# A change to a kernel

A Trainium2 kernel in raw Bass. Each change is traced through the code before it is run; then its result is given, and at the end why.

## The inputs

From the reference program:

~~~python
D_MODEL = 2048
BATCH = 1
SEQ = 256
DEPTH = 2
N_EVEN = (DEPTH + 1) // 2
N_ODD = DEPTH // 2
N_MEM = 256
ROPE_THETA = 500000.0
ROT_FRAC = 4
EPS = 1e-6
Q_BLOCK = 128
MLA_HEADS = 8
MLA_Q_RANK = 512
MLA_KV_RANK = 256
MLA_NOPE = 128
MLA_ROPE = 64
MLA_V = 128
MOBA_HEADS = 8
MOBA_DH = 128
MOBA_BLOCK = 256
MOBA_TOPK = 3
MOBA_QCHUNK = 32
SWA_HEADS = 16
SWA_KV_HEADS = 2
SWA_DH = 64
SWA_WINDOW = 128
DIL_HEADS = 6
DIL_DH = 128
DIL_PATTERNS = ((128, 1), (512, 4), (2048, 16))
MEM_HEADS = 4
MEM_DH = 128
MEMQ_W = MEM_HEADS * MEM_DH
EVEN_VW = MLA_HEADS * MLA_V + MOBA_HEADS * MOBA_DH + MEMQ_W
EVEN_SPLITS = (MLA_Q_RANK, MLA_KV_RANK, MLA_ROPE, 3 * MOBA_HEADS * MOBA_DH, MEMQ_W, EVEN_VW)
EVEN_IN = sum(EVEN_SPLITS)
ODD_VW = SWA_HEADS * SWA_DH + DIL_HEADS * DIL_DH + MEMQ_W
ODD_SPLITS = ((SWA_HEADS + 2 * SWA_KV_HEADS) * SWA_DH, 3 * DIL_HEADS * DIL_DH, MEMQ_W, ODD_VW)
ODD_IN = sum(ODD_SPLITS)
GRID_W = 64
CTX_LEN = 256
N_MIXERS = 2
N_LRU = (DEPTH + 1) // 2
def setup_inputs(seed=0):
    out = dict(first_inputs(seed))
    for name, value in second_inputs(seed + 1).items():
        if name != "x":
            out[name + "_2"] = value
    return out
def setup_inputs(seed=0):
    import zlib
    import numpy as np
    out = dict(_drawn_inputs(seed))
    spreads = {}
    factors = {'ev_norm_g': 8.0,
     'ev_q_norm_g': 8.0,
     'ev_kv_norm_g': 8.0,
     'ev_mem_norm_g': 8.0,
     'od_norm_g': 8.0,
     'od_sinks': 33.362,
     'od_mem_norm_g': 8.0,
     'final_norm_g': 2.807,
     'lru_conv_b_2': 3.117,
     'lru_gate_b_2': 25.695,
     'att_q_norm_2': 8.0,
     'att_k_norm_2': 8.0,
     'att_lambda_2': 6.981,
     'att_subln_2': 4.822}
    for name, (base, spread) in spreads.items():
        noise = np.random.default_rng([zlib.crc32(name.encode()), seed]).standard_normal(out[name].shape)
        drawn = base * np.exp(spread * noise) if base else spread * noise
        out[name] = __import__('jax').numpy.asarray(drawn.astype(out[name].dtype))
    for name, factor in factors.items():
        out[name] = (out[name] * factor).astype(out[name].dtype)
    return out
~~~

## The kernel

This version passes the check below. Parts that the changes do not touch are left out, as marked.

~~~python
import math
from contextlib import ExitStack
import numpy as np
import concourse.bass as bass
from concourse import mybir
F32 = mybir.dt.float32
F32R = mybir.dt.float32r
ACT = mybir.ActivationFunctionType
ALU = mybir.AluOpType
AX = mybir.AxisListType.X
P = 128
SEQ = 256
D = 2048
KT = D // P
TT = SEQ // P
EPS = 1e-6
NEG = -1e30
MLA_HEADS, MLA_QR, MLA_KVR, NOPE, ROPE, MLA_DV = 8, 512, 256, 128, 64, 128
MOBA_HEADS, DH = 8, 128
MEM_HEADS = 4
MEMW = MEM_HEADS * DH
EV_VW = MLA_HEADS * MLA_DV + MOBA_HEADS * DH + MEMW
EV_CKV = MLA_QR
EV_KPE = EV_CKV + MLA_KVR
# ... lines 25 to 34 left out
OD_QD = OD_VC + SWA_KV * SWA_DH
OD_KD = OD_QD + DIL_HEADS * DH
OD_VD = OD_KD + DIL_HEADS * DH
OD_QM = OD_VD + DIL_HEADS * DH
OD_GATE = OD_QM + MEMW
OD_VW = SWA_HEADS * SWA_DH + DIL_HEADS * DH + MEMW
OD_IN = OD_GATE + OD_VW
# ... lines 42 to 47 left out
CHUNK = 512
SLOTS = 4
UNIT = 2 * CHUNK
CONSTS = {}
def _lay_consts():
    at = 0
# ... lines 54 to 63 left out
        at, width = CONSTS[name]
# ... lines 65 to 100 left out
for _t, _tile in enumerate(VECTORS):
    _row = 0
    for _name, _, _n in _tile:
# ... lines 104 to 115 stand in the diff
    for _u in range(_n):
# ... lines 117 to 127 stand in the diff
        self.q, self.k, self.v, self.gate, self.y0 = q, k, v, gate, y0
        self.mask, self.scale = mask, scale
        self.mod_layer, self.mod_chunk0, self.mod0 = mod_layer, mod_chunk0, mod0
        self.mem, self.sink = mem, sink
EV_Y_B = MLA_HEADS
EV_Y_M = MLA_HEADS + MOBA_HEADS
OD_Y_D = SWA_HEADS * SWA_DH // P
OD_Y_M = OD_Y_D + DIL_HEADS
SC128, SC64 = DH ** -0.5, SWA_DH ** -0.5
MEM_EV = Heads("mem_ev", 0, 2, "plain", EV_QM, 0, MEMW, EV_GATE + EV_Y_M * P, EV_Y_M, None, SC128, 0, 0, 0, mem=0)
# ... lines 138 to 149 stand in the diff
    with ctx:
        def sb(name, shape, dtype=F32, owner=ctx):
            return owner.enter_context(nc.sbuf_tensor(name, shape, dtype))
        def sem(name):
            return ctx.enter_context(nc.semaphore(name))
        PS = ctx.enter_context(nc.psum_tensor("ps", [P, 8, CHUNK], F32))
        X = sb("x_res", [P, TT, D])
        CST = sb("consts", [P, NCONST_ALL])
        GT = sb("vectors_t", [P, VEC_COL[-1]])
        CS = sb("cond_t", [P, 4 * KT + P], F32R)
        MODT = sb("mod_t", [P, 2, 48, 2])
        BC = sb("bcast", [P, 272])
        ST = sb("stats", [P, 9, 4])
        HS = sb("head_stats", [P, 2, 16])
        SC = sb("scalars", [P, 512])
# ... lines 165 to 179 left out
        BUF = sb("second_block", [P, 17536])
        FTH = sb("features_hi", [P, KT, 2 * SEQ], F32R)
        FTL = sb("features_lo", [P, KT, 2 * SEQ], F32R)
        def const(name):
            at, width = CONSTS[name]
# ... lines 185 to 187 left out
        def vec(name, k=0, n=1):
            return GT[:, VEC_AT[name] + k:VEC_AT[name] + k + n]
        def at(v, i=None, per=0):
            return v if i is None else i * per + v
# ... lines 192 to 197 left out
        ident = const("ident")
        SUBG, QG, KG, SINK = BC[:, 0:128], BC[:, 128:192], BC[:, 192:256], BC[:, 256:272]
        MKV = MKVB[:].rearrange("p (l t c) -> p l t c", l=2, t=TT)
        HE = HB[:, 0:TT * EV_W].rearrange("p (t c) -> p t c", c=EV_W)
        HO = HB[:, 0:TT * OD_IN].rearrange("p (t c) -> p t c", c=OD_IN)
        MEMX = MEMB[:].rearrange("p (t d) -> p t d", t=TT)
        GR = GRB[:].rearrange("p (v c) -> p v c", c=P)
        HQ = AR[:, 0:TT * EV_LAT].rearrange("p (t c) -> p t c", c=EV_LAT)
        LV, LVP = AR[:, 2048:2304], AR[:, 2304:2432]
        COND = AR[:, 2432:2464].rearrange("p (k v) -> p k v", v=2)
# ... lines 208 to 213 stand in the diff
        KS = a_ks.rearrange("p (a t c) -> p a t c", a=2, t=TT)
        QKT = a_qkt.rearrange("p (a c) -> p a c", a=2)
        QRT = a_qrt.rearrange("p (a c) -> p a c", a=2)
# ... lines 217 to 223 stand in the diff
        FG = BUF[:, 12288:12288 + D]
        TMP_B = BUF[:, 14336:16384].rearrange("p (j c) -> p j c", j=4)
        YL = BUF[:, 0:KT * 2 * SEQ].rearrange("p (k s) -> p k s", s=2 * SEQ)
        l_xc, l_gw, l_ri, SG, l_hs, LAF, LWF = carve(BUF, 8192, (1024, 1024, 2048, 512, 1024, 1024, 1024))
        XC = l_xc.rearrange("p (b c s) -> p b c s", b=2, c=2)
        GW = l_gw.rearrange("p (b j d) -> p b j d", b=2, j=4)
# ... lines 230 to 238 left out
        SQX, SQL, SQC = (SC[:, j:j + 8].rearrange("p (t c) -> p t c", t=TT) for j in (72, 56, 64))
        MSC = SC[:, 440:504]
        G_LAT, G_CTX, G_ATT = BUF[:, 12288:14336], BUF[:, 14336:16384], BUF[:, 0:D]
        ONES = BUF[:, 17408:17536]
        def DIAG(j):
            first = (16384 if j < 8 else D) + (j % 2) * 512
            return BUF[:, first:first + 512].rearrange("p (k d) -> p k d", k=4)
        d_qk, d_v, d_g, d_y, d_qkt, d_e, d_pt, d_os = carve(BUF, 0, (3072, 2048, 1024, 4096, 3072, 2048, 1024, 1024))
        RQK = d_qk.rearrange("p (t c) -> p t c", t=6)
        RV = d_v.rearrange("p (t c) -> p t c", t=4)
        RG = d_g.rearrange("p (t c) -> p t c", t=2)
        DYT = d_y.rearrange("p (k s) -> p k s", s=SEQ)
# ... lines 251 to 257 left out
        DYH, DYL = FTH[:, :, 0:SEQ], FTL[:, :, 0:SEQ]
# ... lines 259 to 262 left out
        s_hi, s_lo, s_lop, s_wused = map(sem, ("weights_hi", "weights_lo_by_vector", "weights_lo_by_gpsimd", "weight_units_used"))
        s_vt, s_vec, s_cond, s_cs = map(sem, ("vectors_transposed", "vectors_ready", "cond_hi", "cond_ready"))
        s_sq, s_sqc, s_ms, s_rt, s_rs = map(sem, ("squares_summed", "chunk_squares_summed", "mean_square", "root_taken", "rstd_ready"))
        s_xn, s_xt, s_tmp, s_xh, s_xl = map(sem, ("rows_normalized", "rows_transposed", "features_scaled", "features_hi", "features_lo"))
        s_ge, s_rh, s_re = map(sem, ("chunk_evicted", "residual_gated", "residual_added"))
        s_rope, s_kpe, s_kpt = map(sem, ("rope_done", "kpe_transposed", "kpe_ready"))
# ... lines 269 to 273 left out
        s_mods, s_modt, s_modb, s_modd, s_msc = map(sem, ("mod_rows_ready", "mod_transposed", "mod_biased", "mod_ready", "mod_scale_ready"))
        s_dve = sem("vector_step")
        s_lam, s_exl, s_ltab, s_xf = map(sem, ("lru_decay_ready", "lru_exp_ready", "lru_table_ready", "x_final"))
        SQUARED = np.cumsum([2, 2, 4, 2, 2, 0, 2]).tolist()
# ... lines 278 to 281 left out
        s_yhi, s_ylo = map(sem, ("y_hi", "y_lo"))
# ... lines 283 to 297 left out
        def landed(U, i=None, per=0):
            return at(16 * (U // SLOTS + 1), i, 16 * per // SLOTS)
        def lo_made(U, i=None, per=0, turns=0):
# ... lines 301 to 305 left out
        def _(sp):
# ... lines 307 to 317 left out
            def unit(U, w, k0, nk, col, n, i=None, per=0):
                dst = RA[:, U % SLOTS, 0:nk * n].rearrange("p (k n) -> p k n", k=nk)
                cols = col if i is None else sp.snap(col)
                if U + per >= SLOTS:
                    sp.wait_ge(*lo_made(U + per - SLOTS, i, per, 1 if per else 0))
                src = w.rearrange("(k p) n -> p k n", p=P)[:, k0:k0 + nk, bass.ds(cols, n)]
                sp.dma_start(dst, src).then_inc(s_w[U % SLOTS], 16)
            def chunks(stage, w, col0, count, n=CHUNK, kt=KT, behind=None):
                per = -(-kt // 2)
                for c in range(count):
                    for u in range(per):
                        unit(UNIT0[stage] + c * per + u, w, u * 2, min(2, kt - u * 2), col0 + c * CHUNK, n)
                        if behind is not None and c * per + u == SLOTS - 1:
                            behind()
# ... lines 332 to 338 left out
            def rest_of_inputs():
                sp.dma_start(X[:], t["x"].rearrange("b (t p) d -> p (b t) d", p=P)).then_inc(s_x, 16)
# ... lines 341 to 349 left out
            chunks("uq", t["ev_w_uq"][0], 0, 3, kt=4)
            chunks("ukv", t["ev_w_ukv"][0], 0, 4, kt=2)
# ... lines 352 to 361 stand in the diff
            def lru_units(i):
                loop = i is not None
                for b in range(2):
                    n = sp.snap(i * 2 + b) if loop else b
                    for part in range(2):
                        for half in range(2):
                            U = UNIT0["lru_in"] + b * 4 + part * 2 + half
# ... lines 369 to 399 left out
        def _(pe):
            def split_ready(U, i=None, per=0):
                pe.wait_ge(*lo_made(U, i, per))
            def multiply(U, k0, nk, kt, n, tiles, x, i=None, per=0, hold=None):
                split_ready(U, i, per)
                wh, wl = (W[:, U % SLOTS, 0:nk * n].rearrange("p (k n) -> p k n", k=nk) for W in (WH, WL))
                for k in range(k0, k0 + nk):
                    for m, bank in tiles:
                        if hold is not None and k == k0 and m == hold[0]:
                            pe.wait_ge(*hold[1])
                        xh, xl = x(k, m)
                        for j, (a, w) in enumerate(((xh, wh), (xh, wl), (xl, wh))):
                            mm = pe.matmul(PS[:, bank, 0:n], a, w[:, k - k0, :], start=(k == 0 and j == 0), stop=(k == kt - 1 and j == 2))
                mm.then_inc(s_wused, 1)
# ... lines 414 to 417 left out
            def chunk(stage, c, kt, n, x, i=None, per=0, step=0):
                g = CHUNK0[stage] + c
                if g >= 2:
                    pe.wait_ge(s_ge, at(g - 1, i, step))
                product(stage, c, kt, n, [(m, 2 * (g % 2) + m) for m in range(TT)], x, i, per)
            def residual(stage, kt):
                for c in range(4):
                    if c >= 2:
                        pe.wait_ge(s_re, RES0[stage] + c - 1)
                    product(stage, c, kt, CHUNK, [(m, 2 * (c % 2) + m) for m in range(TT)], xt)
            def xt(k, m):
                cols = slice(k * SEQ + m * P, k * SEQ + (m + 1) * P)
                return ATH[:, cols], ATL[:, cols]
            fills = [0]
            def to_features(rows, first=0, count=8, before=None):
                for j in range(first, first + count):
                    q = fills[0]
                    if q >= 4:
                        pe.wait_ge(s_tmp, q - 3)
                    if before is not None:
                        before(j)
                    for k in range(2):
                        for tt in range(TT):
                            col = (k * TT + tt) * P
                            mm = pe.transpose(PS[:, 4 + q % 4, col:col + P], rows(tt, 2 * j + k), ident)
                    mm.then_inc(s_xt, 1)
                    fills[0] += 1
            def tiles_of(rows):
# ... lines 446 to 465 stand in the diff
                mod = "mod_" + h.name
                with pe.Fori(0, h.turns) as i:
                    n = lambda a, plus: i * 2 + (h.n0 + a + plus)
                    pair = h.kind == "swa"
                    for a in range(1 if pair else 2):
# ... lines 471 to 473 left out
                        for tt in range(TT):
                            mm = pe.transpose(PS[:, 2 + a, SEQ + tt * P:SEQ + (tt + 1) * P], KS[:, a, tt, :], ident)
                        if h.kind == "mla":
                            for tt in range(TT):
                                mm = pe.transpose(PS[0:ROPE, 6 + a, tt * P:(tt + 1) * P], QS[:, a, tt, NOPE:NOPE + ROPE], ident)
                        mm.then_inc(s_t1, 2 if pair else 1)
                    fill_mod(mod, range(0, 2), i)
                    for a in range(2):
# ... lines 482 to 486 left out
                        for tt in range(TT):
                            mla = h.kind == "mla"
                            mm = pe.matmul(PS[:, 6 + a, tt * SEQ:(tt + 1) * SEQ], qk[:, tt * P:(tt + 1) * P], qk[:, SEQ:2 * SEQ],
# ... lines 490 to 521 left out
                    for a in range(1 if pair else 2):
# ... lines 523 to 525 left out
                        mm.then_inc(s_yt, 2 if pair else 1)
# ... lines 527 to 530 left out
            for v, rows in enumerate(VEC_ROWS):
                mm = pe.transpose(PS[:, 0, v * P:v * P + rows], GR[0:rows, v, :], ident[0:rows, 0:rows])
            mm.then_inc(s_vt, 1)
# ... lines 534 to 550 left out
            to_features(tiles_of(X), 4, 4)
            chunk("mkv1", 1, KT, CHUNK, mem1)
# ... lines 553 to 573 stand in the diff
                chunk("ukv", c, 2, CHUNK, lambda k, m: xt(k + 4, m))
            pe.wait_ge(s_ge, CHUNK0["od_b"])
            head_loop(MLA)
            pe.wait_ge(s_ye, 20 + 2)
            pe.wait_ge(s_modd, SWA[0].mod0 + 1)
            residual("ev_out", EV_VW // P)
            def x_complete(stage):
                return lambda j: pe.wait_ge(s_re, RES0[stage] + j // 2 + 1)
            to_features(tiles_of(X), before=x_complete("ev_out"))
            features_ready()
# ... lines 584 to 595 stand in the diff
            pe.wait_ge(s_re, RES0["lru_out"])
            pe.wait_ge(s_xn, 1)
# ... lines 598 to 600 left out
            with pe.Fori(0, KT // 2) as i:
                for b in range(2):
                    n = lambda plus: i * 2 + (b + plus)
                    pe.wait_ge(s_xc, n(1))
                    for part in range(2):
                        if part:
                            pe.wait_ge(s_gs, n(1))
                        for half in range(2):
                            U = UNIT0["lru_in"] + b * 4 + part * 2 + half
                            split_ready(U, i, 8)
                            features_ready(0 if half else 4)
                            for k in range(8):
                                w = slice(k * P, (k + 1) * P)
                                kk = half * 8 + k
                                for j, (W, x) in enumerate(((WH, FTH), (WH, FTL), (WL, FTH))):
                                    mm = pe.matmul(PS[:, part * 2 + b, :], W[:, U % SLOTS, w], x[:, kk, :],
                                                   start=(kk == 0 and j == 0), stop=(kk == KT - 1 and j == 2))
                            mm.then_inc(s_wused, 1)
# ... lines 619 to 640 left out
            product("lru_out", 0, KT, CHUNK, all_tiles(0), lru_y)
# ... lines 642 to 645 left out
            product("lru_out", 1, KT, CHUNK, all_tiles(1), ft)
            for c in range(2, 4):
                pe.wait_ge(s_re, RES0["lru_out"] + c - 1)
                product("lru_out", c, KT, CHUNK, all_tiles(c), ft)
# ... lines 650 to 672 left out
                multiply(UNIT0["att_in"] + 32 + u, 2 * v, 2, KT, CHUNK, tiles, ft, i, 32, hold)
# ... lines 674 to 703 left out
            def weights_values(i, s):
# ... lines 705 to 708 left out
                for kt in range(4):
                    mm = pe.matmul(PS[:, 7, 0:P], DPT[:, s % 2, kt * P:(kt + 1) * P], RV[:, kt, j * P:(j + 1) * P],
                                   start=(kt == 0), stop=(kt == 3))
                mm.then_inc(s_e11, 1)
            def y_transposes(i, bank):
                pe.wait_ge(s_oy, i + 1)
                for j in range(4):
                    for tt in range(TT):
                        col = (j % 2 * TT + tt) * P
                        mm = pe.transpose(PS[:, bank + j // 2, col:col + P], OS[:, tt, j * P:(j + 1) * P], ident)
                mm.then_inc(s_dyt, 1)
# ... lines 720 to 731 left out
            to_features(tiles_of(XN), 0, 4)
            lat = fills[0] - 4
# ... lines 734 to 739 stand in the diff
                    pe.wait_ge(s_xn, 4)
                if u >= 4:
# ... lines 742 to 785 left out
        def _(act):
# ... lines 787 to 796 left out
            def his(stage, units, n=UNIT, i=None, per=0):
                for u in units:
                    hi(UNIT0[stage] + u, n, i, per)
            def squares(r, rows, junk):
                for j, row in enumerate(rows):
                    if SQUARED[r] - len(rows) + j:
                        act.wait_ge(s_sq, SQUARED[r] - len(rows) + j)
                    act.activation(junk[:, 0:row.shape[-1]], row, ACT.Square, accum_out=ST[:, r, j:j + 1]).then_inc(s_sq, 1)
            sums = [0]
            def chunk_squares(tiles, sums_of, c, junk):
                for tt in range(TT):
                    if sums[0]:
                        act.wait_ge(s_sqc, sums[0])
                    act.activation(junk, tiles[:, tt, c * CHUNK:(c + 1) * CHUNK], ACT.Square, accum_out=sums_of[:, tt, c:c + 1]).then_inc(s_sqc, 1)
                    sums[0] += 1
            def root(r, n):
                act.wait_ge(s_ms, r + 1)
                act.activation(ST[:, r, 0:n], ST[:, r, 0:n], ACT.Sqrt).then_inc(s_rt, 1)
            fills = [0]
            def scale_features(scale, shift, tmp, first=0, count=8):
                for j in range(first, first + count):
                    q = fills[0]
                    fills[0] += 1
                    act.wait_ge(s_xt, q + 1)
                    if q >= 4:
                        act.wait_ge(s_xl, q - 3)
                    for k in range(2):
                        ins = act.activation(tmp[:, q % 4, k * SEQ:(k + 1) * SEQ], PS[:, 4 + q % 4, k * SEQ:(k + 1) * SEQ], ACT.Identity,
                                             scale=scale(2 * j + k), bias=0.0 if shift is None else shift(2 * j + k))
                    ins.then_inc(s_tmp, 1)
            def evict(stage, c, dest, r, j0=0, n=CHUNK, silu=False, i=None, step=0):
                g = CHUNK0[stage] + c
                act.wait_ge(s_wused, at(multiplied(stage, c), i, 8 * step))
                for m in range(TT):
                    ins = act.activation(dest(m), PS[:, 2 * (g % 2) + m, 0:n], ACT.Silu if silu else ACT.Copy,
                                         scale=ST[:, r, j0 + m:j0 + m + 1])
                ins.then_inc(s_ge, 1)
# ... lines 834 to 903 left out
            narrow = 2 * (EV_LAT - EV_CKV)
# ... lines 905 to 910 left out
            def to_rows(H, c, i=None):
                return lambda m: H[:, m, c * CHUNK:(c + 1) * CHUNK] if i is None else H[:, m, bass.ds(i * 1024 + c * CHUNK, CHUNK)]
            def split_and_evict(stage, H, c, r, silu, i=None):
# ... lines 914 to 921 stand in the diff
                for c in range(7, 9):
# ... lines 923 to 934 stand in the diff
            uq = lambda c: (lambda m: HE[:, m, EV_QA + c * CHUNK:EV_QA + (c + 1) * CHUNK])
            ukv = lambda c: (lambda m: HE[:, m, EV_KVA + c * CHUNK:EV_KVA + (c + 1) * CHUNK])
# ... lines 937 to 949 left out
            act.wait_ge(s_re, RES0["od_out"])
# ... lines 951 to 954 left out
            with act.Fori(0, 4) as i:
                for c in range(2):
                    split_and_evict("od_b", HO, c, 3, False, i)
            with act.Fori(0, 1) as i:
# ... lines 959 to 968 stand in the diff
                head_loop(h)
# ... lines 970 to 977 stand in the diff
            root(4, 2)
            act.wait_ge(s_sq, SQUARED[4])
            for c, units in enumerate((range(18, 22), range(22, 31), range(31, 36))):
                his("od_out", units)
                act.wait_ge(s_re, RES0["od_out"] + c + 1)
                chunk_squares(X, SQX, c, BUF[:, 0:CHUNK])
            his("lru_in", range(0, 4))
            act.wait_ge(s_re, RES0["lru_out"])
# ... lines 986 to 992 left out
            for tt in range(TT):
                act.wait_ge(s_xf, tt + 1)
                if tt:
                    act.wait_ge(s_sq, SQUARED[6] - 1)
                act.activation(BUF[:, 0:D], X[:, tt, :], ACT.Square, accum_out=ST[:, 6, tt:tt + 1]).then_inc(s_sq, 1)
# ... lines 998 to 1001 left out
            def y_hi(first, count, dest, src):
                for k in range(first, first + count):
                    act.copy(dest[:, k, :], src[:, k, :]).then_inc(s_yhi, 1)
# ... lines 1005 to 1031 left out
            def gate_rows_out(dest, j, bank):
                act.wait_ge(s_gb, j + 1)
                act.copy(dest[:, j % 4 * CHUNK:(j % 4 + 1) * CHUNK], PS[:, bank, :]).then_inc(s_gbe, 1)
# ... lines 1035 to 1038 left out
            act.dma_start(CX, t["ctx_2"].rearrange("b (t p) d -> p (b t) d", p=P)).then_inc(s_cx2, 16)
# ... lines 1040 to 1043 left out
            def lru_squares(c):
                act.wait_ge(s_re, RES0["lru_out"] + c + 1)
                chunk_squares(X, SQL, c, BUF[:, 7680:8192])
                chunk_squares(CX, SQC, c, BUF[:, 7680:8192])
            for c in range(2, 4):
                his("lru_out", range(8 * c, 8 * c + 8))
# ... lines 1050 to 1057 stand in the diff
                for u in units:
                    hi(UNIT0["att_in"] + 32 + u if not isinstance(i, int) else UNIT0["att_in"] + 32 * (i + 1) + u, UNIT,
                       None if isinstance(i, int) else i, 32)
            def take_chunk(i, part, dest, tiles, bank, silu=False):
                act.wait_ge(s_wused, i * 32 + (UNIT0["att_in"] + 32 + 8 * part + 8))
# ... lines 1063 to 1065 left out
            def exponentials(i, s):
                act.wait_ge(s_e4, i * 8 + (s + 1))
                for c in range(2):
                    ins = act.activation(DE[:, s % 2, c, :], PS[:, 4 + c, :], ACT.Exp, bias=NM[:, s % 2, c:c + 1],
                                         accum_out=LS[:, s % 2, c:c + 1])
# ... lines 1071 to 1111 left out
            with act.Fori(0, GROUPS - 1) as i:
                exponentials(i, 0)
                for s in range(8):
# ... lines 1115 to 1117 left out
                        exponentials(i, s + 1)
                    att_hi(i, [2 * s + 5])
                    if s == 3:
# ... lines 1121 to 1128 stand in the diff
                if s < 7:
                    exponentials(last, s + 1)
                his("att_out", [j + 4 for j in OUT_FILL[s][1:]])
# ... lines 1132 to 1144 left out
        def _(dve):
# ... lines 1146 to 1150 left out
            def lo(U, n=UNIT, i=None, per=0):
                dve.wait_ge(s_hi, at(U + 1, i, per))
                dve.tensor_tensor(out=WL[:, U % SLOTS, 0:n], in0=RA[:, U % SLOTS, 0:n], in1=WH[:, U % SLOTS, 0:n].bitcast(F32),
                                  op=ALU.subtract).then_inc(s_lo, 1)
            def los(stage, units, n=UNIT, i=None, per=0):
                for u in units:
                    lo(UNIT0[stage] + u, n, i, per)
            def mean_square(r, widths):
                dve.wait_ge(s_sq, SQUARED[r])
                first = 0
                for n, width in widths:
                    ins = dve.tensor_scalar(ST[:, r, first:first + n], ST[:, r, first:first + n], 1.0 / width, EPS, ALU.mult, ALU.add)
                    first += n
                ins.then_inc(s_ms, 1)
# ... lines 1165 to 1168 left out
            def rstd(r, n):
                dve.wait_ge(s_rt, r + 1)
                dve.reciprocal(ST[:, r, 0:n], ST[:, r, 0:n]).then_inc(s_rs, 1)
            fills = [0]
            def split_features(dest_hi, dest_lo, tmp, first=0, count=8):
                for j in range(first, first + count):
                    q = fills[0]
                    fills[0] += 1
                    dve.wait_ge(s_tmp, q + 1)
# ... lines 1178 to 1182 left out
                    dve.tensor_tensor(out=dest_lo(j), in0=src, in1=h.bitcast(F32), op=ALU.subtract).then_inc(s_xl, 1)
            def rope(x, table, rot, heads):
# ... lines 1185 to 1196 left out
                dve.sem_inc(s_rope, 1)
            def residual_add(stage, c):
                dve.wait_ge(s_wused, multiplied(stage, c))
                for m in range(TT):
# ... lines 1201 to 1215 stand in the diff
            def head_loop(h):
                H = HE if h in EV_LOOPS else HO
                def modulation_lo(i, units):
                    for u in units:
                        U = UNIT0["mod_" + h.name] + u
# ... lines 1221 to 1341 left out
            los("ev_a", range(8, 16), 2 * (EV_LAT - EV_CKV))
            los("ev_b", range(8))
# ... lines 1344 to 1369 stand in the diff
                if c:
                    los("ev_out", range(10 * c, 10 * c + 4))
# ... lines 1372 to 1381 left out
            dve.wait_ge(s_ge, CHUNK0["od_b"] + 6)
            rope(lambda tt: HO[:, tt, 0:OD_VC].rearrange("p (h c) -> p h c", c=SWA_DH)[:, :, 0:16], "r16", 16, 18)
# ... lines 1384 to 1397 stand in the diff
                    j = 2 * l + w
                    dve.scalar_tensor_tensor(out=MSC[:, 16 * j:16 * j + 16], in0=MODT[:, l, KT:2 * KT, w], scalar=1.0,
                                             in1=vec("norm_g_2", 16 * l, 16), op0=ALU.add, op1=ALU.mult).then_inc(s_msc, 1)
            def normalized(dest, rows, r):
                dve.wait_ge(s_rs, r + 1)
# ... lines 1403 to 1409 stand in the diff
            los("od_out", range(18, 22))
            residual_add("od_out", 1)
# ... lines 1412 to 1432 left out
            def conv(n, b):
                dve.wait_ge(s_wused, n(0) * 4 + (UNIT0["lru_in"] + 2))
# ... lines 1435 to 1467 left out
            def y_lo(first, count, dest_hi, dest_lo, src, base):
                for k in range(first, first + count):
                    dve.wait_ge(s_yhi, base + k + 1)
                    dve.tensor_tensor(out=dest_lo[:, k, :], in0=src[:, k, :], in1=dest_hi[:, k, :].bitcast(F32),
                                      op=ALU.subtract).then_inc(s_ylo, 1)
# ... lines 1473 to 1492 left out
            def gate_diagonals(j, layer, w):
                if j >= 2:
                    dve.wait_ge(s_gb, j - 1)
# ... lines 1496 to 1504 stand in the diff
                for m in range(len(tiles)):
                    ins = dve.tensor_tensor(out=scratch[:, m * CHUNK:(m + 1) * CHUNK], in0=PS[:, bank + m, :], in1=gates[m][:, cols], op=ALU.mult)
                ins.then_inc(s_rh, 1)
                dve.wait_ge(s_rh, q + 1 - RES0["lru_out"])
                for m in range(len(tiles)):
# ... lines 1510 to 1518 stand in the diff
            for j in range(2, 8):
                gate_diagonals(j, 0, j // 4)
# ... lines 1521 to 1523 left out
            for c in range(2, 4):
                los("lru_out", range(8 * c, 8 * c + 4))
# ... lines 1526 to 1533 stand in the diff
            split_features(part(FTH, 1), part(FTL, 1), TMP_B)
            rstd(8, 2)
# ... lines 1536 to 1646 left out
                assert done[0] == PER_HEADS
                projections_behind(i, True)
# ... lines 1649 to 1656 stand in the diff
                    maxima(last, s + 1)
                    combine(last, s + 1, link)
# ... lines 1659 to 1684 left out
        def _(pool):
            def stage_heads(h):
                H = HE if h in EV_LOOPS else HO
                wq = NOPE + ROPE if h.kind == "mla" else P
                wk = NOPE + MLA_DV if h.kind == "mla" else P
                with pool.Fori(0, h.turns) as i:
# ... lines 1691 to 1703 left out
                    for u in range(8):
                        if LO_BY[UNIT0["mod_" + h.name] + u][0]:
                            weights_lo(UNIT0["mod_" + h.name] + u, i)
            def weights_lo(U, i=None):
# ... lines 1708 to 1723 stand in the diff
            def block_vectors(b, n):
                pool.tensor_copy(BV[:, b, :], LTAB[:, n, :] if isinstance(n, int) else LTAB[:, bass.ds(n, 1), :].squeeze(1)).then_inc(s_bv, 1)
            def lru_ix(b, i=None):
                pool.wait_ge(s_sg, at(b + 2, i, 2))
# ... lines 1728 to 1765 left out
~~~

## The check

Each version is built for the chip and then run in the instruction-level simulator with its race detector on. The run must end, and the outputs must be finite and agree with the reference within bounds. A version can fail by a data race, a semaphore race, a deadlock, NaN or inf, wrong values, a read of memory that it has not written, or a refusal by the build. The simulator fills memory that was never written with NaN and refuses most reads of bytes that still belong to an earlier tile.

## Change 1, to the kernel above

~~~diff
--- before.py
+++ after.py
@@ -104,12 +104,12 @@
         VEC_AT[_name] = VEC_COL[_t] + _row
         _row += _n
 STAGES = (("mkv0", 16), ("mkv1", 16), ("ev_a", 16), ("ev_b", 96), ("mod_mem_ev", 16), ("mod_moba", 32), ("uq", 6), ("ukv", 4),
-          ("mod_mla", 32), ("ev_out", 40), ("od_b", 96), ("od_c", 8), ("mod_swa0", 32), ("mod_swa1", 32), ("mod_dil", 24),
-          ("mod_mem_od", 16), ("mod_last", 8), ("od_out", 36), ("lru_in", 64), ("lru_out", 32), ("att_in", 128), ("att_out", 32))
+          ("mod_mla", 32), ("ev_out", 40), ("od_b", 96), ("od_c", 16), ("mod_swa0", 32), ("mod_swa1", 32), ("mod_dil", 24),
+          ("mod_mem_od", 16), ("od_out", 36), ("lru_in", 64), ("lru_out", 32), ("att_in", 128), ("att_out", 32))
 UNIT0 = {}
 LO_BY = []
 def by_gpsimd(stage, u):
-    return stage == "lru_in" or (stage.startswith("mod_") and stage != "mod_last" and u % 8 in (4, 5, 6))
+    return stage == "lru_in" or (stage.startswith("mod_") and u % 8 in (4, 5, 6))
 _made = [0, 0]
 for _name, _n in STAGES:
     UNIT0[_name] = len(LO_BY)
@@ -117,11 +117,11 @@
         _pool = by_gpsimd(_name, _u)
         LO_BY.append((_pool, _made[_pool]))
         _made[_pool] += 1
-CHUNK_UNITS = {name: 8 for name, _ in STAGES} | {"uq": 2, "ukv": 1, "ev_out": 10, "od_out": 9}
+CHUNK_UNITS = {name: 8 for name, _ in STAGES} | {"uq": 2, "ukv": 1, "od_c": 16, "ev_out": 10, "od_out": 9}
 def multiplied(stage, c):
     return UNIT0[stage] + (c + 1) * CHUNK_UNITS[stage]
 CHUNK0 = {"mkv0": 0, "mkv1": 2, "ev_a": 4, "ev_b": 6, "uq": 18, "ukv": 21, "od_b": 25, "od_c": 37}
-RES0 = {"ev_out": 0, "od_out": 4, "lru_out": 8, "att_out": 12}
+RES0 = {"ev_out": 0, "od_out": 4, "lru_out": 8, "att_out": 13}
 class Heads:
     def __init__(self, name, n0, turns, kind, q, k, v, gate, y0, mask, scale, mod_layer, mod_chunk0, mod0, mem=None, sink=None):
         self.name, self.n0, self.turns, self.kind = name, n0, turns, kind
@@ -138,12 +138,13 @@
 MOBA = Heads("moba", 4, 4, "plain", EV_QKV, EV_QKV + 1024, EV_QKV + 2048, EV_GATE + EV_Y_B * P, EV_Y_B, "causal", SC128, 0, 2, 2)
 MLA = Heads("mla", 12, 4, "mla", EV_QA, EV_KVA, EV_KVA + NOPE, EV_GATE, 0, "causal", (NOPE + ROPE) ** -0.5, 0, 6, 6)
 SWA = [Heads(f"swa{j}", 20 + 8 * j, 4, "swa", 512 * j, OD_KC + 64 * j, OD_VC + 64 * j, OD_GATE + 512 * j, 4 * j, "swa", SC64,
-             1, 4 * j, 10 + 4 * j, sink=8 * j) for j in range(2)]
-DIL = Heads("dil", 36, 3, "plain", OD_QD, OD_KD, OD_VD, OD_GATE + OD_Y_D * P, OD_Y_D, "dil", SC128, 1, 8, 18)
-MEM_OD = Heads("mem_od", 42, 2, "plain", OD_QM, 0, MEMW, OD_GATE + OD_Y_M * P, OD_Y_M, None, SC128, 0, 10, 21, mem=1)
+             1, 4 * j, 11 + 4 * j, sink=8 * j) for j in range(2)]
+DIL = Heads("dil", 36, 3, "plain", OD_QD, OD_KD, OD_VD, OD_GATE + OD_Y_D * P, OD_Y_D, "dil", SC128, 1, 8, 19)
+MEM_OD = Heads("mem_od", 42, 2, "plain", OD_QM, 0, MEMW, OD_GATE + OD_Y_M * P, OD_Y_M, None, SC128, 0, 10, 22, mem=1)
 EV_LOOPS = (MEM_EV, MOBA, MLA)
 OD_LOOPS = (*SWA, DIL, MEM_OD)
 N_HEADS = 46
+MOD_ALONE = 10
 N_MOD = 24
 def build(nc, t, consts, out):
     ctx = ExitStack()
@@ -208,6 +209,7 @@
         CSV = CS[:, 0:4 * KT].rearrange("p (k v) -> p k v", v=4)
         JUNK_A = AR[:, 3072:3072 + D]
         TMP_X = AR[:, 0:2048].rearrange("p (j c) -> p j c", j=4)
+        JUNK_LAT = AR[:, 1664:2176]
         TMP_LAT = AR[:, 3072:5120].rearrange("p (j c) -> p j c", j=4)
         a_qs, a_ks, a_qkt, a_qrt, KPT, a_s, a_pt, a_ys = carve(AR, 0, (768, 512, 1024, 512, 256, 1024, 1024, 512))
         QS = a_qs.rearrange("p (a t c) -> p a t c", a=2, t=TT)
@@ -217,7 +219,7 @@
         S = a_s.rearrange("p (a t c) -> p a t c", a=2, t=TT)
         PT = a_pt.rearrange("p (a c) -> p a c", a=2)
         YS = a_ys.rearrange("p (a t c) -> p a t c", a=2, t=TT)
-        ROT_A, ROT_B = a_s[:, 0:512], a_s[:, 512:1024]
+        ROT_A, ROT_B = AR[:, 4608:5120], AR[:, 5120:5632]
         MODS_EV, MODS_OD = HB[:, TT * EV_W:TT * EV_W + CHUNK], a_qrt
         NM, LS, RL, ES, SN = (HS[:, :, j:j + 2] for j in (0, 2, 4, 6, 8))
         XN, CN, CX = (BUF[:, j * TT * D:(j + 1) * TT * D].rearrange("p (t d) -> p t d", t=TT) for j in range(3))
@@ -352,10 +354,11 @@
             mod_loop(MLA)
             chunks("ev_out", t["ev_w_out"][0], 0, 4, kt=EV_VW // P)
             chunk_loop("od_b", t["od_w_in"][0], 0, OD_IN // CHUNK)
-            chunks("od_c", t["od_w_in"][0], OD_IN // CHUNK * CHUNK, 1, n=OD_IN % CHUNK)
+            for u in range(KT // 2):
+                unit(UNIT0["od_c"] + 2 * u, t["od_w_in"][0], 2 * u, 2, OD_IN // CHUNK * CHUNK, OD_IN % CHUNK)
+                unit(UNIT0["od_c"] + 2 * u + 1, t["mod_w_2"][1], 2 * u, 2, 11 * CHUNK, CHUNK)
             for h in OD_LOOPS:
                 mod_loop(h)
-            chunks("mod_last", t["mod_w_2"][1], 11 * CHUNK, 1)
             chunks("od_out", t["od_w_out"][0], 0, 4, kt=OD_VW // P)
             gwv = t["lru_gate_w_2"][0].rearrange("d g n c e -> c d g n e")
             lw = t["lru_w_in_2"][0]
@@ -446,20 +449,20 @@
                 return lambda tt, k: rows[:, tt, k * P:(k + 1) * P]
             def features_ready(ahead=0):
                 pe.wait_ge(s_xl, fills[0] - ahead)
-            def fill_mod(stage, units, i=None):
+            def fill_mod(stage, units, i=None, step=1, bank=0):
                 for u in units:
-                    U = UNIT0[stage] + u
-                    split_ready(U, i, 8)
+                    U = UNIT0[stage] + step * u + step - 1
+                    split_ready(U, i, 0 if i is None else 8)
                     for k in range(2 * u, 2 * u + 2):
                         for W in (WH, WL):
-                            mm = pe.matmul(PS[:, 0, :], CS[:, 4 * k:4 * k + P], W[:, U % SLOTS, k % 2 * CHUNK:(k % 2 + 1) * CHUNK],
+                            mm = pe.matmul(PS[:, bank, :], CS[:, 4 * k:4 * k + P], W[:, U % SLOTS, k % 2 * CHUNK:(k % 2 + 1) * CHUNK],
                                            start=(k == 0 and W is WH), stop=(k == KT - 1 and W is WL))
                     mm.then_inc(s_wused, 1)
-            def turn_mod(m, rows, i=None):
+            def turn_mod(m, rows, i=None, bank=1):
                 pe.wait_ge(s_mods, at(m + 1, i, 1))
                 pe.wait_ge(s_modd, at(m + 1, i, 1))
                 for j in range(4):
-                    mm = pe.transpose(PS[:, 1, j * P:(j + 1) * P], rows[:, j * P:(j + 1) * P], ident)
+                    mm = pe.transpose(PS[:, bank, j * P:(j + 1) * P], rows[:, j * P:(j + 1) * P], ident)
                 mm.then_inc(s_modt, 1)
             def head_loop(h):
                 H = HE if h in EV_LOOPS else HO
@@ -553,21 +556,26 @@
             features_ready()
             chunk("ev_a", 0, KT, CHUNK, xt)
             chunk("ev_a", 1, KT, EV_LAT - EV_CKV, xt)
-            with pe.Fori(0, 6) as i:
-                for c in range(2):
+            for c in range(2):
+                chunk("ev_b", c, KT, CHUNK, xt)
+            pe.wait_ge(s_ge, CHUNK0["ev_b"])
+            to_features(tiles_of(HQ), 0, 3)
+            pe.wait_ge(s_rope, 1)
+            pe.wait_ge(s_xl, fills[0] - 3)
+            for tt in range(TT):
+                mm = pe.transpose(PS[0:ROPE, 7, tt * P:(tt + 1) * P], HQ[:, tt, EV_KPE:EV_KPE + ROPE], ident)
+            mm.then_inc(s_kpe, 1)
+            with pe.Fori(0, 5) as i:
+                for c in range(2, 4):
                     chunk("ev_b", c, KT, CHUNK, xt, i, 16, 2)
             pe.wait_ge(s_ge, CHUNK0["uq"])
-            pe.wait_ge(s_rope, 1)
-            to_features(tiles_of(HQ), 0, 3)
-            for tt in range(TT):
-                mm = pe.transpose(PS[0:ROPE, 3, tt * P:(tt + 1) * P], HQ[:, tt, EV_KPE:EV_KPE + ROPE], ident)
-            mm.then_inc(s_kpe, 1)
-            features_ready()
             pe.wait_ge(s_kpt, 1)
+            pe.wait_ge(s_tmp, fills[0])
             pe.wait_ge(s_cs, 1)
             head_loop(MEM_EV)
             head_loop(MOBA)
             pe.wait_ge(s_modd, MLA.mod0 + 1)
+            features_ready()
             for c in range(3):
                 chunk("uq", c, 4, CHUNK, xt)
             for c in range(4):
@@ -584,12 +592,15 @@
             with pe.Fori(0, 6) as i:
                 for c in range(2):
                     chunk("od_b", c, KT, CHUNK, xt, i, 16, 2)
-            chunk("od_c", 0, KT, OD_IN % CHUNK, xt)
+            pe.wait_ge(s_ge, CHUNK0["od_c"] - 1)
+            for u in range(KT // 2):
+                multiply(UNIT0["od_c"] + 2 * u, 2 * u, 2, KT, OD_IN % CHUNK, [(m, 2 + m) for m in range(TT)], xt)
+                fill_mod("od_c", [u], None, 2, 4)
+            turn_mod(MOD_ALONE, MODS_OD, None, 5)
             pe.wait_ge(s_ge, CHUNK0["od_c"] + 1)
+            pe.wait_ge(s_modd, MOD_ALONE + 2)
             for h in OD_LOOPS:
                 head_loop(h)
-            fill_mod("mod_last", range(8))
-            turn_mod(N_MOD - 1, MODS_OD)
             pe.wait_ge(s_ye, N_HEADS + 2)
             pe.wait_ge(s_modd, N_MOD + 1)
             residual("od_out", OD_VW // P)
@@ -734,6 +745,8 @@
             for u in range(8):
                 if u < 4:
                     to_features(tiles_of(XN), 4 + u, 1)
+                if u == 0:
+                    pe.wait_ge(s_re, RES0["att_out"])
                 pe.wait_ge(s_xl, lat + u + 1)
                 att_unit(-1, u)
                 if u == 4:
@@ -914,8 +927,18 @@
                 his(stage, range(8 * c + 8, 8 * c + 12), i=i, per=16)
                 evict(stage, c, to_rows(H, c, i), r, silu=silu, i=i, step=2)
                 his(stage, range(8 * c + 12, 8 * c + 16), i=i, per=16)
-            with act.Fori(0, 3) as i:
-                for c in range(2):
+            split_and_evict("ev_b", HE, 0, 1, False)
+            his("ev_b", range(16, 20))
+            act.wait_ge(s_ge, CHUNK0["ev_b"])
+            for j, (first, end) in enumerate(((0, MLA_QR), (0, MLA_QR), (EV_CKV, EV_KPE), (EV_CKV, EV_KPE))):
+                act.wait_ge(s_sq, SQUARED[1] + j)
+                act.activation(JUNK_LAT[:, 0:end - first], HQ[:, j % 2, first:end], ACT.Square, accum_out=ST[:, 2, j:j + 1]).then_inc(s_sq, 1)
+            evict("ev_b", 1, to_rows(HE, 1), 1)
+            scale_features(lambda k: vec("ev_q_norm_g", k) if k < 4 else vec("ev_kv_norm_g", k - 4), None, TMP_LAT, 0, 3)
+            his("ev_b", range(20, 24))
+            root(2, 4)
+            with act.Fori(0, 2) as i:
+                for c in range(2, 4):
                     split_and_evict("ev_b", HE, c, 1, False, i)
             split_and_evict("ev_b", HE, 6, 1, False)
             with act.Fori(0, 2) as i:
@@ -923,12 +946,6 @@
                     split_and_evict("ev_b", HE, c, 1, True, i)
             his("mod_mem_ev", range(0, 4))
             evict("ev_b", 11, to_rows(HE, 11), 1, silu=True)
-            act.wait_ge(s_rope, 2)
-            squares(2, [HQ[:, j % 2, lo:hi_] for j, (lo, hi_) in enumerate(((0, MLA_QR), (0, MLA_QR), (EV_CKV, EV_KPE), (EV_CKV, EV_KPE)))],
-                    JUNK_A)
-            act.wait_ge(s_sq, SQUARED[2])
-            scale_features(lambda k: vec("ev_q_norm_g", k) if k < 4 else vec("ev_kv_norm_g", k - 4), None, TMP_LAT, 0, 3)
-            root(2, 4)
             head_loop(MEM_EV)
             head_loop(MOBA)
             act.wait_ge(s_rs, 3)
@@ -959,10 +976,12 @@
                 for c in range(8, 10):
                     split_and_evict("od_b", HO, c, 3, True, i)
             split_and_evict("od_b", HO, 10, 3, True)
-            narrow = 2 * (OD_IN % CHUNK)
-            his("od_c", range(0, 4), narrow)
+            def od_c_his(units):
+                for u in units:
+                    his("od_c", [u], UNIT if u % 2 else 2 * (OD_IN % CHUNK))
+            od_c_his(range(0, 4))
             evict("od_b", 11, to_rows(HO, 11), 3, silu=True)
-            his("od_c", range(4, 8), narrow)
+            od_c_his(range(4, 16))
             his("mod_swa0", range(0, 4))
             evict("od_c", 0, lambda m: HO[:, m, OD_IN // CHUNK * CHUNK:OD_IN], 3, n=OD_IN % CHUNK, silu=True)
             for h in OD_LOOPS:
@@ -970,8 +989,7 @@
             act.wait_ge(s_ys, N_HEADS)
             act.dma_start(CX, t["ctx_2"].rearrange("b (t p) d -> p (b t) d", p=P)).then_inc(s_ctx, 16)
             act.dma_start(FG, t["final_norm_g"].unsqueeze(0).to_broadcast([P, D])).then_inc(s_fg, 16)
-            his("mod_last", range(4, 8))
-            his("od_out", range(0, 13))
+            his("od_out", range(4, 13))
             act.wait_ge(s_ctx, 16)
             squares(4, token_tiles(CX), BUF[:, 0:D])
             his("od_out", range(13, 18))
@@ -1050,8 +1068,11 @@
                 lru_squares(c - 2)
             his("att_in", range(0, 4))
             lru_squares(2)
-            lru_squares(3)
+            act.wait_ge(s_re, RES0["lru_out"] + 4)
+            chunk_squares(X, SQL, 3, BUF[:, 7680:8192])
             root(7, 2)
+            act.wait_ge(s_re, RES0["lru_out"] + 5)
+            chunk_squares(CX, SQC, 3, BUF[:, 7680:8192])
             scale_features(mod_scale(2), mod_shift(1, 0), TMP_B)
             root(8, 2)
             def att_hi(i, units):
@@ -1121,8 +1142,9 @@
                         take_chunk(i, 0, RQK[:, 4:6, :], 2, 0)
                 projections_behind(i, True)
             last = GROUPS - 1
+            y_hi(0, 2, DYH, DYT)
             exponentials(last, 0)
-            y_hi(0, 4, DYH, DYT)
+            y_hi(2, 2, DYH, DYT)
             for s in range(8):
                 his("att_out", [OUT_FILL[s][0] + 4])
                 weights_out(last, s)
@@ -1201,15 +1223,15 @@
                     x = X[:, m, c * CHUNK:(c + 1) * CHUNK]
                     ins = dve.tensor_tensor(out=x, in0=PS[:, 2 * (c % 2) + m, :], in1=x, op=ALU.add)
                 ins.then_inc(s_re, 1)
-            def mod_rows(stage, rows, i=None):
-                dve.wait_ge(s_wused, at(UNIT0[stage] + 8, i, 8))
-                dve.tensor_copy(rows[0:4, :], PS[0:4, 0, :]).then_inc(s_mods, 1)
-            def mod_columns(m, layer, c, i=None):
+            def mod_rows(stage, rows, i=None, units=8, bank=0):
+                dve.wait_ge(s_wused, at(UNIT0[stage] + units, i, 8))
+                dve.tensor_copy(rows[0:4, :], PS[0:4, bank, :]).then_inc(s_mods, 1)
+            def mod_columns(m, layer, c, i=None, bank=1):
                 dve.wait_ge(s_modt, at(m + 1, i, 1))
                 first = at(4 * c, i, 4)
                 bias = GT[:, bass.ds(first + (VEC_AT["mod_b_2"] + 48 * layer), 4)]
                 to = MODT[:, layer, bass.ds(first, 4), :]
-                rows = PS[:, 1, :].rearrange("p (k w) -> p k w", w=P)
+                rows = PS[:, bank, :].rearrange("p (k w) -> p k w", w=P)
                 dve.tensor_tensor(out=to, in0=rows[:, :, 0:2], in1=bias.unsqueeze(2).to_broadcast([P, 4, 2]), op=ALU.add).then_inc(s_modb, 1)
                 dve.wait_ge(s_modb, at(m + 1, i, 1))
                 dve.tensor_tensor(out=to, in0=rows[:, :, 2:4], in1=to, op=ALU.add).then_inc(s_modd, 1)
@@ -1344,26 +1366,30 @@
             dve.wait_ge(s_consta, 16)
             dve.wait_ge(s_ge, CHUNK0["ev_b"])
             rope(lambda tt: HQ[:, tt, EV_KPE:EV_KPE + ROPE].unsqueeze(1), "mla", ROPE, 1)
-            with dve.Fori(1, 6) as i:
+            los("ev_b", range(8, 20))
+            mean_square(2, [(2, MLA_QR), (2, MLA_KVR)])
+            dve.wait_ge(s_kpe, 1)
+            dve.tensor_copy(KPT[0:ROPE, :], PS[0:ROPE, 7, 0:SEQ]).then_inc(s_kpt, 1)
+            los("ev_b", range(20, 24))
+            rstd(2, 4)
+            with dve.Fori(3, 6) as i:
                 los("ev_b", range(8), i=i, per=8)
             dve.wait_ge(s_ge, CHUNK0["ev_b"] + 4)
             rope(lambda tt: HE[:, tt, EV_QKV:EV_QKV + 2048].rearrange("p (h c) -> p h c", c=DH)[:, :, 0:32], "r32", 32, 16)
             with dve.Fori(6, 12) as i:
                 los("ev_b", range(8), i=i, per=8)
             los("mod_mem_ev", range(0, 4))
+            dve.wait_ge(s_wused, multiplied("ev_b", 11))
             split_features(x_hi, x_lo, TMP_LAT, 0, 3)
-            dve.wait_ge(s_kpe, 1)
-            dve.tensor_copy(KPT[0:ROPE, :], PS[0:ROPE, 3, 0:SEQ]).then_inc(s_kpt, 1)
-            mean_square(2, [(2, MLA_QR), (2, MLA_KVR)])
-            rstd(2, 4)
+            dve.wait_ge(s_ge, CHUNK0["uq"])
             head_loop(MEM_EV)
             head_loop(MOBA)
             los("uq", range(4, 6))
             los("ukv", range(4))
-            los("mod_mla", range(4))
             dve.wait_ge(s_ge, CHUNK0["ukv"])
             rope(lambda tt: HE[:, tt, EV_QA:EV_KVA].rearrange("p (h c) -> p h c", c=NOPE + ROPE)[:, :, NOPE:NOPE + ROPE],
                  "mla", ROPE, MLA_HEADS)
+            los("mod_mla", range(4))
             head_loop(MLA)
             link(dve.memset(MODS_OD, 0.0))
             for c in range(4):
@@ -1384,14 +1410,14 @@
             rope(lambda tt: HO[:, tt, OD_QD:OD_VD].rearrange("p (h c) -> p h c", c=DH)[:, :, 0:32], "r32", 32, 12)
             with dve.Fori(8, 12) as i:
                 los("od_b", range(8), i=i, per=8)
-            los("od_c", range(8), 2 * (OD_IN % CHUNK))
+            for u in range(16):
+                los("od_c", [u], UNIT if u % 2 else 2 * (OD_IN % CHUNK))
+            mod_rows("od_c", MODS_OD, None, 16, 4)
+            mod_columns(MOD_ALONE, 1, 11, None, 5)
             los("mod_swa0", range(4))
             dve.wait_ge(s_ge, CHUNK0["od_c"] + 1)
             for h in OD_LOOPS:
                 head_loop(h)
-            los("mod_last", range(4, 8))
-            mod_rows("mod_last", MODS_OD)
-            mod_columns(N_MOD - 1, 1, 11)
             dve.wait_ge(s_modd, N_MOD + 1)
             for l in range(2):
                 for w in range(2):
@@ -1403,7 +1429,7 @@
                 for tt in range(TT):
                     ins = dve.tensor_scalar(dest[:, tt, :], rows[:, tt, :], ST[:, r, tt:tt + 1], None, ALU.mult)
                 ins.then_inc(s_xn, 1)
-            los("od_out", range(0, 13))
+            los("od_out", range(4, 13))
             residual_add("od_out", 0)
             los("od_out", range(13, 18))
             mean_square(4, [(2, D)])
@@ -1496,9 +1522,9 @@
                 for k in range(4):
                     ins = dve.tensor_scalar(DIAG(j)[:, k, :], ident, MODT[:, layer, 2 * KT + 4 * (j % 4) + k, w:w + 1], None, ALU.mult)
                 ins.then_inc(s_dg, 1)
-            def gated_residual(stage, c, used, tiles, gates, bank, rows, scratch):
+            def gated_residual(stage, c, used, tiles, gates, bank, rows, scratch, again=0):
                 cols = slice(c * CHUNK, (c + 1) * CHUNK)
-                q = RES0[stage] + c
+                q = RES0[stage] + c + again
                 dve.wait_ge(s_wused, used)
                 dve.wait_ge(s_gbe, rows)
                 dve.wait_ge(s_re, q)
@@ -1510,9 +1536,10 @@
                     x = tiles[m][:, cols]
                     ins = dve.tensor_tensor(out=x, in0=scratch[:, m * CHUNK:(m + 1) * CHUNK], in1=x, op=ALU.add)
                 ins.then_inc(s_re, 1)
-            def lru_residual(c):
-                gated_residual("lru_out", c, multiplied("lru_out", c), [CX[:, 0, :], CX[:, 1, :], X[:, 0, :], X[:, 1, :]], [G_CTX, G_CTX, G_LAT, G_LAT], 4 * ((c + 1) % 2),
-                               8, BUF[:, 0:2048])
+            def lru_residual(c, first=0, count=4, again=0):
+                tiles = [CX[:, 0, :], CX[:, 1, :], X[:, 0, :], X[:, 1, :]][first:first + count]
+                gated_residual("lru_out", c, multiplied("lru_out", c), tiles, [G_CTX, G_CTX, G_LAT, G_LAT][first:first + count],
+                               4 * ((c + 1) % 2) + first, 8, BUF[:, 0:2048], again)
             for j in range(2):
                 gate_diagonals(j, 0, 0)
             los("lru_out", range(6, 12))
@@ -1526,8 +1553,9 @@
                 lru_residual(c - 1)
                 los("lru_out", range(8 * c + 4, 8 * c + 8))
             los("att_in", range(0, 4))
-            lru_residual(3)
+            lru_residual(3, 2, 2)
             mean_square_of_chunks(7, SQL, 8 * TT + 3 * TT)
+            lru_residual(3, 0, 2, 1)
             rstd(7, 2)
             normalized(XN, X, 7)
             mean_square_of_chunks(8, SQC, 12 * TT)
@@ -1649,8 +1677,9 @@
             last = GROUPS - 1
             link, done = linker(s_dstep, last, PER_HEADS)
             maxima(last, 0)
+            y_lo(0, 2, DYH, DYL, DYT, KT)
             combine(last, 0, link)
-            y_lo(0, 4, DYH, DYL, DYT, KT)
+            y_lo(2, 2, DYH, DYL, DYT, KT)
             for s in range(8):
                 los("att_out", [OUT_FILL[s][0] + 4])
                 if s < 7:
@@ -1708,16 +1737,16 @@
                 pool.wait_ge(s_hi, at(U + 1, i, 8))
                 pool.tensor_tensor(out=WL[:, U % SLOTS, :], in0=RA[:, U % SLOTS, :], in1=WH[:, U % SLOTS, :].bitcast(F32),
                                    op=ALU.subtract).then_inc(s_lop, 1)
-            pool.wait_ge(s_ge, CHUNK0["uq"])
+            pool.wait_ge(s_ge, CHUNK0["ev_b"] + 7)
             pool.wait_ge(s_kpt, 1)
             pool.wait_ge(s_ms, 3)
             stage_heads(MEM_EV)
             pool.wait_ge(s_rope, 2)
             stage_heads(MOBA)
-            pool.wait_ge(s_ge, CHUNK0["od_b"])
+            pool.wait_ge(s_ge, CHUNK0["ukv"] + 1)
             pool.wait_ge(s_rope, 3)
             stage_heads(MLA)
-            pool.wait_ge(s_ge, CHUNK0["od_c"] + 1)
+            pool.wait_ge(s_ge, CHUNK0["od_b"] + 6)
             pool.wait_ge(s_rope, 5)
             for h in OD_LOOPS:
                 stage_heads(h)
~~~

### Trace

1. The hunks, in order.
   - STAGES, LO_BY and CHUNK_UNITS: `od_c` grows from 8 to 16 units and `mod_last` goes. `RES0["att_out"]` becomes 13.
   - Heads: `mod0` of SWA, DIL and MEM_OD goes up by one; `MOD_ALONE = 10`.
   - Buffers: `JUNK_LAT = AR[1664:2176]`; ROT_A/ROT_B move to AR 4608:5632.
   - Sync DMA: `od_c` alternates narrow units with `mod_w_2[1]` units.
   - PE: `fill_mod` and `turn_mod` take a bank; the latent transposes move between `ev_b` chunks 1 and 2 and use bank 7; `od_c` uses banks 2 to 5; `mod_last` goes; one new `s_re` wait before att_unit.
   - ACT: latent squares, scaling and root move up; `od_c` his alternate widths; CX squares for chunk 3 are split off; y_hi is split.
   - DVE: the matching moves, `mod_rows("od_c", ..., 16, 4)`, and the residual for chunk 3 in two halves.
   - Pool: lower `s_ge` thresholds.

2. AR spaces. EV_LAT is 512+256+64 = 832, so HQ takes 0:1664 and JUNK_LAT starts at its end. Does JUNK_LAT hit TMP_X slot 3 (1536:2048)? Its split is over, because PE runs `features_ready()` before `ev_a`, and the squares follow `ev_a`'s evictions. It also covers LV at 2048:2176; the lines that read LV are left out, so that point stays open.

3. ROT against TMP_LAT. ROT_A 4608:5120 is TMP_LAT slot 3. The printed fills come in fours or eights, and the latent fills are three. With a multiple of four before them they take slots 0 to 2 (3072:4608) and PSUM banks 4 to 6, which leaves slot 3 for rope and bank 7 for the kpe transpose. The wait `s_xl, fills[0] - 3` covers the earlier user of bank 7. For rope 3, ROT lies over MOBA's PT and YS; DVE waits `s_ge` 21, so the `uq` chunks ran on PE after MOBA's reads. This closes.

4. Can the early latent part deadlock? ACT makes hi of `ev_b` 8..15 around evicting chunk 0, then 16..19, for which PE must have used 12..15. DVE makes lo 8..19 after rope 1, which waits `s_ge` 6. ACT's squares wait `s_sq` 4, 5, 6, 7; SQUARED is 2, 4, 8, 10, 12, 12, 14. DVE's `mean_square(2)` waits 8, then takes `s_kpe`, copies KPT and makes lo 20..23. ACT makes those hi after scaling and then runs `root(2)` with `s_ms` 3. `rstd` comes last. No cycle.

5. Loop trips. ACT `Fori(0, 2)` with c = 2, 3 evicts chunks 2, 3 and then 4, 5; chunk 6 follows, then 7 to 10, then 11. PE runs five trips of c = 2, 3: chunks 2 to 11. DVE's first loop makes units 24 to 47 (i = 3..5) and the next makes 48 to 95. The counts meet.

6. May the split overwrite ATH while `ev_b` reads it? DVE first waits `s_wused` for `multiplied("ev_b", 11)`, so the last chunk has been multiplied. MEM_EV and MOBA have y0 16 and 8, above feature tiles 0..5, and PE calls `features_ready()` before `uq`.

7. Pool. Before MEM_EV it waits `s_ge` 13, `s_kpt` 1 and `s_ms` 3; the last two close HQ's readers. Before MLA it waits `s_ge` 22, only the first `ukv` chunk. Two heads take 2×256 = 512 columns, exactly that chunk. PE enters MLA only after `s_ge` 25. The pool's wait between turns is in left-out lines, so nothing is concluded from it.

8. Modulation counts. `turn_mod(m)` on PE waits `s_modd` ≥ m+1, and `mod_columns` ends with `.then_inc(s_modd, 1)`. Before MLA, six modulations are done (0..5) and PE waits `MLA.mod0 + 1` = 7. At the end PE waits `N_MOD + 1` = 25 after 24 of them. Both thresholds fit one starting increment, so after modulation m the value is m+2.

9. The renumbering. New ids: mem_ev 0..1, moba 2..5, mla 6..9, alone 10, swa 11..18, dil 19..21, mem_od 22..23. The total stays 24, and the new `pe.wait_ge(s_modd, MOD_ALONE + 2)` = 12 agrees with step 8.

10. Which other lines use a changed `mod0`? PE, after `head_loop(MLA)`, has outside every hunk:
   `pe.wait_ge(s_ye, 20 + 2)`
   `pe.wait_ge(s_modd, SWA[0].mod0 + 1)`
   `residual("ev_out", EV_VW // P)`
   Before the change this asked for 10+1 = 11, the value after MLA's modulation 9. `SWA[0]` now has `11 + 4 * j` with j = 0, so it asks for 12.

11. Can `s_modd` reach 12 there? MLA's last modulation, 9, gives 11. The twelfth needs modulation 10, that is `mod_columns(MOD_ALONE, 1, 11, None, 5)` on DVE. It waits `s_modt` ≥ 11, which comes from PE's `turn_mod(MOD_ALONE, MODS_OD, None, 5)`. That stands on the PE queue after `ev_out`, `od_b` and the `od_c` multiplies, all behind this wait. PE therefore waits for an increment that only its own later instruction can bring about. Could another increment supply it? The MODS_OD memset goes through `link`, and the printed lines show no other `s_modd` increment here. The exact thresholds 7, 12 and 25 also leave no spare count. The Trainium skill's page on debugging hangs names an unsatisfiable set of waits as a usual cause of a kernel hang.

12. Who follows it in? DVE's `residual_add("ev_out", 0)` waits `s_wused` for `ev_out` chunk 0, which PE never multiplies. ACT and the DMA queue run out of free weight slots. No schedule escapes.

13. Remaining places, briefly. `od_c`: PE waits `s_ge` 36 before using banks 2 and 3 again, and `multiplied("od_c", 0)` is UNIT0+16, matching the interleaved units. The split residual for chunk 3 raises `s_re` to 12 for X and 13 for CX; `RES0["att_out"]` = 13 and the new PE wait fit this. Its second half reads banks 0 and 1 with `first` = 0, its first half banks 2 and 3. The split y_hi and y_lo keep their order and count.

14. Weighing. The open LV overlap is only possible, resting on left-out lines. The wait for 12 is met on every schedule, at `ev_out`, before the odd block and the output. The forecast is a hang.

Verdict before the run: it deadlocks (chance of passing: 4 in 100).

### Result

The version deadlocked.

~~~text
DeadlockException: Deadlock detected!
simulate(): machine quiescent with 18 timeline(s) still parked — deadlock:
  core 0 I-10106: parked on SemWait { wait: SyncWait { sync_type: semaphore, id: 117, ant_name: Some("weight_units_used"), wait_mode: sem_ge_imm, wait_value: Some(235), wait_reg: None }, receive_overhead_ns: 8 }
  core 0 I-13157: parked on SemWait { wait: SyncWait { sync_type: semaphore, id: 114, ant_name: Some("weights_hi"), wait_mode: sem_ge_imm, wait_value: Some(239), wait_reg: None }, receive_overhead_ns: 7 }
[cut]
~~~

## Trying a fix

Steps 10 and 11 found this: PE waits for `s_modd` 12 with modulation 9 leaving 11. `weight_units_used` 235 follows: `ev_out` starts at unit 234, which PE never uses. `weights_hi` 239 is the lo of unit 238, in the same slot. PE's own line falls in the cut part.

~~~diff
--- before.py
+++ after.py
@@ -584,5 +584,5 @@
             head_loop(MLA)
             pe.wait_ge(s_ye, 20 + 2)
-            pe.wait_ge(s_modd, SWA[0].mod0 + 1)
+            pe.wait_ge(s_modd, MOD_ALONE + 1)
             residual("ev_out", EV_VW // P)
             def x_complete(stage):
~~~

`MOD_ALONE + 1` is 11, the value that modulation 9 leaves, so banks 0 and 1 are still handed over before `ev_out` writes them. PE can then reach `turn_mod(MOD_ALONE, ...)`, and the later waits 12 and 25 fit the counts. What remains open is the possible overlap of `JUNK_LAT` with `LV`, and the pool's earlier staging, both resting on left-out lines. A pass is more likely than not. Chance of passing: 80 in 100.

The patched version passed the check.

The patched version passed, which confirms the wait for 12 as the only fault the check finds; it was not run on a chip. The patch cures it: PE still waits until modulation 9 has been read out, with no extra order, and every part of the change is kept. No other printed threshold needs mending. That the `LV` overlap and the pool's earlier staging do no harm was seen in the simulator only.

## Why change 1 failed

A queue cannot pass a wait whose missing increment depends on a later instruction of that same queue. This comes from the code: PE runs its waits in program order. Before the change `SWA[0].mod0` was one past MLA's last modulation, so the untouched line asked for exactly what MLA's turns supply. A chip would be harmed too (not run): the Trainium skill's page on debugging hangs names unsatisfiable waits as a hang's cause.

The trace in hindsight. Steps 10 and 11 decided the case. One claim in step 12 misplaces DVE's stop: "DVE's `residual_add("ev_out", 0)` waits `s_wused` for `ev_out` chunk 0". That wait would be for 244; DVE likely stops earlier, at the `lo` of unit 238. Step 1's "use bank 7" holds only for the kpe transpose; the latent fills take banks 4 to 6, as step 3 says. Step 3's "The printed fills come in fours or eights" overlooks the single fills of `to_features(tiles_of(XN), 4 + u, 1)`; they come after the latent fills and leave its slots and banks unchanged. The starting increment in step 8 rested on unprinted lines; the pass of the patched version supports it. The LV overlap in step 2 and the pool's turn waits in step 7 were left open; the patched version keeps both and passes, which settles them for the simulator only.

To carry over. When a change renumbers ids that semaphore thresholds are built from, search the unchanged lines for every wait that uses them and recount which increments come before it. An id moved past a gap can raise the threshold to include an event placed later on the same queue.
